# A change to a kernel

A Trainium2 kernel in raw Bass. Each change is traced through the code before it is run; then its result is given, and at the end why.

## The inputs

From the reference program:

~~~python
D_MODEL = 1024
BATCH = 1
SEQ = 512
DEPTH = 2
N_MIXERS = 2
N_NSA_LAYERS = (DEPTH + N_MIXERS - 1) // N_MIXERS
N_SSD_LAYERS = DEPTH // N_MIXERS
NSA_HEADS = 16
NSA_HEAD_DIM = 64
NSA_KV_GROUPS = 4
NSA_HEADS_PER_GROUP = NSA_HEADS // NSA_KV_GROUPS
COMP_BLOCK = 32
COMP_STRIDE = 16
COMP_HIDDEN = 256
SEL_BLOCK = 64
N_SELECT = 16
N_LOCAL_BLOCKS = 2
WINDOW = 512
N_BRANCHES = 3
WIN_Q_BLOCK = 128
SEL_Q_BLOCK = 16
NSA_Q_DIM = NSA_HEADS * NSA_HEAD_DIM
NSA_KV_DIM = NSA_KV_GROUPS * NSA_HEAD_DIM
NSA_PROJ_DIM = NSA_Q_DIM + 2 * N_BRANCHES * NSA_KV_DIM + NSA_HEADS * N_BRANCHES
SSD_EXPAND = 2
SSD_D_INNER = SSD_EXPAND * D_MODEL
SSD_HEAD_DIM = 64
SSD_HEADS = SSD_D_INNER // SSD_HEAD_DIM
SSD_GROUPS = 4
SSD_STATE = 128
SSD_CONV = 4
SSD_CHUNK = 128
SSD_CONV_DIM = SSD_D_INNER + 2 * SSD_GROUPS * SSD_STATE
SSD_PROJ_DIM = SSD_D_INNER + SSD_CONV_DIM + SSD_HEADS
FFN_HIDDEN = 2816
FFN_CONV = 3
RMS_EPS = 1e-6
NEG_INF = -1e30
SEL_FORCE = 1e9
DEPTH_2 = 1
CHUNK = 64
def setup_inputs(seed=0):
    out = dict(first_inputs(seed))
    for name, value in second_inputs(seed + 1).items():
        if name != "x":
            out[name + "_2"] = value
    return out
def setup_inputs(seed=0):
    import zlib
    import numpy as np
    out = dict(_drawn_inputs(seed))
    spreads = {}
    factors = {'ssd_conv_b': 3.601, 'ssd_d': 3.685, 'ada_b_2': 3.679, 'norm_gains_2': 8.0}
    for name, (base, spread) in spreads.items():
        noise = np.random.default_rng([zlib.crc32(name.encode()), seed]).standard_normal(out[name].shape)
        drawn = base * np.exp(spread * noise) if base else spread * noise
        out[name] = __import__('jax').numpy.asarray(drawn.astype(out[name].dtype))
    for name, factor in factors.items():
        out[name] = (out[name] * factor).astype(out[name].dtype)
    return out
~~~

## The kernel

This version passes the check below. Parts that the changes do not touch are left out, as marked.

~~~python
from contextlib import ExitStack
import numpy as np
import concourse.bass as bass
from concourse import mybir
F32 = mybir.dt.float32
F32R = mybir.dt.float32r
ALU = mybir.AluOpType
ACT = mybir.ActivationFunctionType
AX = mybir.AxisListType
P = 128
S = 512
NT = S // P
D = 1024
KD = D // P
FH = 2816
KF = FH // P
# ... lines 17 to 23 left out
NZ = 16
# ... lines 25 to 31 left out
IN_RING = (0, 1, 6, 7, 2, 3)
OUT_BANKS = {"CONV_OUT": (0, 1, 6, 7, 0, 1, 2, 3), "SSD_OUT": (7, 3, 6, 1, 0, 1, 2, 3)}
HELD = 4
# ... lines 35 to 37 left out
SLOTS = 4
RAWS = 3
# ... lines 40 to 47 left out
START, TILES, PARTS, FIRST = {}, {}, {}, {}
PANELS, PLACE, AT = [], [], {}
def order_of(name, n, parts, lead):
    held = HELD if name in SEAMS else 0
    order = [(t, p) for p in range(len(parts)) for t in range(lead)]
# ... lines 53 to 55 left out
SEAMS = ["NSA_OUT", "DOWN1", "SSD_OUT", "DOWN2", "CONV_OUT", "DOWN3"]
_at8 = _at22 = 0
for _name, _n, _parts, _lead in PHASES:
    START[_name], TILES[_name], PARTS[_name], FIRST[_name] = len(PANELS), _n, _parts, _lead
    for _t, _p in order_of(_name, _n, _parts, _lead):
        AT[_name, _t, _p] = len(PANELS)
# ... lines 62 to 64 left out
        else:
            PANELS.append(("w8", _at8 + _t * len(_parts) + _p, 0, NARROW.get((_name, _t), 8)))
    if _parts is THIRDS:
        _at22 += _n
# ... lines 69 to 103 stand in the diff
SG3 = 2 * KF
GATE_PANEL, DT_PANEL = AT["NSA_IN", 8, 0], AT["SSD_IN", CH, 0]
def panel(name, t, p=0):
# ... lines 107 to 113 left out
def cols_of(half):
    return slice(half * S // 2, (half + 1) * S // 2)
# ... lines 116 to 118 left out
_n = 0
for _name, _k in OPERANDS:
    XT[_name] = _n
    _n += _k
EV, MV = {}, {}
_n = 0
for _name, _k in [("NSA_IN", 17), ("UP1", 44), ("SSD_IN", 41), ("UP2", 44), ("CONV_IN", 24), ("UP3", 44)]:
    EV[_name] = _n
    _n += _k
MV = {_name: 8 * _n for _n, _name in enumerate(SEAMS)}
HV = {_name: HELD * _n for _n, _name in enumerate(SEAMS)}
RES = {_name: 16 * _n for _n, _name in enumerate(SEAMS)}
# ... lines 131 to 135 left out
HEAD, TAIL = 0, 1
# ... lines 137 to 148 left out
MADE = {"CONV_IN": 2 * KF + NZ, "UP3": 2 * KF + NZ + 3 * KD}
# ... lines 150 to 156 left out
_n = 0
for _name, _k in PARAMS:
# ... lines 159 to 171 left out
USERS, TURN_AT, PACK_AT, SCORE_AT = [], {}, {}, {}
# ... lines 173 to 199 left out
        self.eng, self.sem, self.n, self.off = eng, sem, 0, 0
# ... lines 201 to 204 left out
    def wait(self, value=None):
        self.eng.wait_ge(self.sem, self.n + self.off if value is None else value)
def build(nc, w8, w22, xT, params, heads, w_cmp, w_ada, out):
    with ExitStack() as ctx:
        def sem(name):
            return ctx.enter_context(nc.semaphore(name))
        base = [16512]
        def sb(name, shape, dt=F32, at=None):
            size = 4 * int(np.prod(shape[1:]))
            size = (size + 31) // 32 * 32
            if at is None:
                at = base[0]
                base[0] += size
            assert at + size <= 229344, (name, at + size)
            t = nc.alloc_sbuf_tensor_at(name, shape, dt, offset=at)
            where[name] = at
            return t
        where = {}
        h = sb("h", [P, KD, S])
        raw = [sb(f"raw{k}", [P, D]) for k in range(RAWS)]
        whi = [sb(f"whi{k}", [P, D], F32R) for k in range(SLOTS)]
        wlo = [sb(f"wlo{k}", [P, D], F32R) for k in range(SLOTS)]
# ... lines 227 to 239 left out
        def at(kb):
            return arena + int(kb * 1024)
        xhi = sb("xhi", [P, KD, S], F32R, at(0))
        xlo = sb("xlo", [P, KD, S], F32R, at(16))
# ... lines 244 to 253 left out
        WIN = 32
# ... lines 255 to 319 left out
        t_hi = sb("t_hi", [P, 4, 4, S // 2], F32R, at(48))
# ... lines 321 to 324 left out
            + [at(32 + 2 * k) for k in range(6)]
        hid_f = [sb(f"hid_f{k}", [P, S], F32, hid_at[k]) for k in range(KF)]
# ... lines 327 to 334 stand in the diff
        cum_rows = nc.dram_tensor("cum_rows", (NT, SH, P), F32, kind="Internal").ap()
        exp_rows = nc.dram_tensor("exp_rows", (NT, SH, P), F32, kind="Internal").ap()
        bank = [ctx.enter_context(nc.psum_tensor(f"bank{k}", [P, 512], F32)) for k in range(8)]
        stat_ps, bc_ps = bank[5], bank[4]
        s_raw = [sem(f"raw_landed{k}") for k in range(RAWS + 1)]
# ... lines 340 to 348 left out
        s_pe = sem("panels_multiplied")
        s_ev = sem("in_tiles_taken")
# ... lines 351 to 373 left out
        s_sg = sem("gates_silu")
        s_hid = sem("hidden_made")
# ... lines 376 to 447 left out
        s_tlo = sem("operand_sums_lo")
        s_wsum = sem("weight_sums_made")
# ... lines 450 to 457 stand in the diff
        block = ctx.enter_context(nc.Block())
        def segs(U):
# ... lines 460 to 473 left out
        def out_done(eng, s):
            if s % 4 == 3:
                eng.wait_ge(s_xt, XT["NSA_OUT"] + s // 4 + 1)
# ... lines 477 to 483 left out
        def gates_of(t):
            at_ = 24 * (t // 4) + 3 * (t % 4)
# ... lines 486 to 492 left out
        def in_ring_left(before, name):
            last = {IN_RING[c % 6]: c for c in range(TILES[before])}
            return [[(s_ev, EV[before] + last[out_bank(name, t)] + 1)] for t in range(8)]
        def out_banks_left(name):
            last = {out_bank(name, t): t for t in range(8)}
            return [[(s_m, MV[name] + last[b] + 1)] if b in last else [] for b in IN_RING]
        def pair_bank(n, role):
            return bank[IN_RING[(3, 0)[n % 2] + "XYZ".index(role)]]
        def half_of(role_bank):
            return role_bank[:, 0:S // 2]
# ... lines 503 to 515 stand in the diff
                return two
# ... lines 517 to 526 stand in the diff
            return (bank[7], bank[3])[half] if q in ON_PE else stat_ps
        def bc_bank(q):
            return bank[2] if q in ON_PE else bc_ps
        @block.sync
        def _(sp):
            sp.dma_start(par[:, 0:64], params[:, 0:64]).then_inc(s_gain, 16)
            def load(g):
# ... lines 534 to 542 stand in the diff
                    sp.wait_ge(s_raw[k], 16 * RAW_NTH[g])
                panel_of = (w8 if src == "w8" else w22)[at_][:, off * P:(off + nb) * P]
                sp.dma_start(raw[k][:, 0:nb * P], panel_of).then_inc(s_raw[k], 16)
            def load_ada(n):
                if n >= ADA_RING:
                    sp.wait_ge(s_ada_w[n % ADA_RING], 16 * (n // ADA_RING))
                    sp.wait_ge(s_ada_k, n - ADA_RING + 1)
                sp.dma_start(ada_w[:, n % ADA_RING, :], w_ada[n // KD, n % KD])\
                    .then_inc(s_ada_w[n % ADA_RING], 16)
            def load_tokens(j):
                sp.dma_start(h[:, j, :], xT[:, j, :]).then_inc(s_x[j], 16)
            def store_rows(rows, tile, made, n):
                sp.wait_ge(made, 1)
                sp.dma_start(rows.rearrange("c h t -> h c t"), tile[:, :, :]).then_inc(s_stored, 16)
                sp.wait_ge(s_stored, 16 * n)
# ... lines 558 to 607 left out
            at_ = RES["DOWN3"]
# ... lines 609 to 619 left out
        def _(pool):
# ... lines 621 to 642 left out
            def add_update(name, half, js=range(KD)):
                for j in js:
                    pool.wait_ge(s_add, RES[name] + KD * half + j + 1)
                    hs = cols_of(half)
                    pool.tensor_tensor(h[:, j, hs], tmp[:, j % 2, hs], h[:, j, hs], ALU.add).then_inc(s_h, 1)
            pool.wait_ge(s_sq, 1)
            pool.memset(vz[:, :, :, :], 0.0).then_inc(s_vz, 1)
# ... lines 650 to 655 stand in the diff
                pool.wait_ge(s_stk, G - 4 + 1)
                pool.tensor_tensor(state[:, hs, :], state[:, hs, :],
                                   acs[:, 2, c, hs].unsqueeze(2).to_broadcast([P, 8, HD]),
                                   ALU.mult).then_inc(s_sm, 1)
            def decay_x(G):
                c, hs = G // 4, slice(8 * (G % 4) + (4 if G >= 4 else 0), 8 * (G % 4) + 8)
# ... lines 662 to 677 left out
                if 4 <= G - 1 < 4 * (NT - 1):
                    decay_state(G - 1)
# ... lines 680 to 702 stand in the diff
        def _(pe):
            def token_sums(to, src, half, first, last):
                for t in tiles_of(half):
                    mm = pe.matmul(to[:, t:t + 1], src[:, t * P:(t + 1) * P], ones[:, 0:1],
                                   start=first and t == tiles_of(half)[0], stop=last, skip_group_check=True)
# ... lines 708 to 743 left out
            def product(bk, g, kb, k, last, hi, lo, tok=slice(0, S), split=False):
                w = g % SLOTS
                cols = slice(kb * P, (kb + 1) * P)
                x_hi = hi(k, tok) if callable(hi) else hi[:, k, tok]
                x_lo = lo(k, tok) if callable(lo) else lo[:, k, tok]
# ... lines 749 to 797 stand in the diff
                    mm = pe.matmul(bk[cg, :], w_dt[:, kb, :], h[:, kb, :], start=kb < 4, stop=kb >= KD - 4)
                return mm
            def project_in(name, q, freed, between=(), in_head=(), third=None):
                def tile_free(t):
                    pe.wait_ge(s_lo, made(panel(name, t)))
                    if t >= 6:
                        pe.wait_ge(s_ev, EV[name] + t - 6 + 1)
# ... lines 805 to 807 left out
                def lead(half, tiles, hooks=()):
                    for kb in range(KD):
                        pe.wait_ge(s_xt, XT[name] + KD * half + kb + 1)
                        for t in tiles:
# ... lines 812 to 814 left out
                            if half == TAIL and kb == KD - 1:
                                mm.then_inc(s_pe, 1)
# ... lines 817 to 819 left out
                first = 4 if third else 3
                lead(HEAD, (0, 1, 2), in_head)
                if third:
                    lead(HEAD, (3,), third)
# ... lines 824 to 830 stand in the diff
                    tile_free(t)
                    if panel(name, t) == DT_PANEL:
                        dt_tile(in_bank(t)).then_inc(s_pe, 1)
                        continue
                    for kb in range(KD):
                        if q is not None and t == first + 1 and kb == 2:
# ... lines 837 to 840 left out
                    mm.then_inc(s_pe, 1)
            def project_out(name, hi, lo, q, freed, skip=0, only=None, ada=None, between=(), in_tail=()):
# ... lines 843 to 874 left out
                off, nb = parts[0]
# ... lines 876 to 884 left out
                for p in range(1, len(parts)):
                    off, nb = parts[p]
# ... lines 887 to 895 left out
                held = range(TILES[name] - HELD, TILES[name])
# ... lines 897 to 945 left out
            for c in range(V_FIRST, V_FIRST + 4):
                pe.wait_ge(s_lo, c + 1)
                w = c % SLOTS
                for kk in range(2):
                    k = 2 * (c - V_FIRST) + kk
                    cols = slice(kk * S, (kk + 1) * S)
# ... lines 952 to 958 left out
            def compress_in(kv):
# ... lines 960 to 963 left out
                for hh in range(2):
                    for m in range(16):
                        at_ = (m % 8) * (WIN + 2) + m // 8
# ... lines 967 to 1229 left out
            def shifted_seam(q, post, out_name, in_name, hi, lo, freed, ada=None):
# ... lines 1231 to 1235 left out
                def spread_tail():
                    pe.wait_ge(s_hid, MADE[in_name] + KD)
# ... lines 1238 to 1241 left out
                           third=[((3, j - 5), step(sums_shifted, q, TAIL, j)) for j in range(5, 8)]
                           + [((3, 5), spread_tail)])
            shifted_seam(Q_CONV_PRE, Q_F2_POST, "DOWN2", "CONV_IN", hid_hi, hid_lo, in_ring_left("UP2", "DOWN2"),
# ... lines 1245 to 1252 stand in the diff
        @block.scalar
        def _(act):
            chain = Chain(act, s_act)
            def weight_hi(g):
# ... lines 1257 to 1259 left out
                if g in (GATE_PANEL, DT_PANEL):
                    act.activation(small[:, 14:15], par[:, 0:1], ACT.Copy).then_inc(s_hi, 1)
# ... lines 1262 to 1269 stand in the diff
            def stats_root(q, half=None):
                act.wait_ge(s_stat, NORM[q, half])
                act.activation(root[:, few(half)], stat_bank(q, half)[:, few(half)], ACT.Sqrt, scale=1.0 / D,
                               bias=eps).then_inc(s_sqrt, 1)
            def stats_keep(q):
                act.wait_ge(s_bc, NORM[q, None])
                act.activation(rstd_b[:, :], bc_ps[:, :], ACT.Copy).then_inc(s_rb, 1)
            def square(src, j, used, used_at):
                if j >= 2:
                    act.wait_ge(used, used_at + max(1, j - 2))
                act.activation(sqr[:, j % 2, :], src, ACT.Square).then_inc(s_sa, 1)
# ... lines 1281 to 1332 left out
            def ffn_up(name, layer, hidden_before, q):
                st, ev = START[name], EV[name]
# ... lines 1335 to 1636 left out
            st = START["CONV_IN"]
            for c in range(24):
                weight_hi(st + c + SLOTS)
                if c >= 16:
                    act.wait_ge(s_hid, MADE["CONV_IN"] + 2 * KD + c - 16 + 1)
                    act.activation(yc_hi[:, c - 16, :], cyt[:, c % 2, :], ACT.Copy).then_inc(s_xh, 1)
# ... lines 1643 to 1665 stand in the diff
                act.activation(t_hi[:, t, :, :], t_f[:, t, :, :], ACT.Copy).then_inc(s_thi, 1)
            def hidden_hi(k):
                act.wait_ge(s_hid, base_t + k + 1)
                hid_hi_free(act, k)
                act.activation(hid_hi_last(k, slice(0, S)), hid_f[k][:, :].rearrange("p (a n) -> p a n", a=2),
# ... lines 1671 to 1720 stand in the diff
                    weight_hi(START["DOWN3"] + 2)
                if k == 17:
                    weight_hi(START["DOWN3"] + 3)
            project_out("DOWN3", m_last, Q_F3_POST)
            for k in range(HELD):
                take_tail("DOWN3", m_last, k)
            stats_root(Q_F3_POST, TAIL)
        @block.vector
        def _(dve):
            chain = Chain(dve, s_dve)
            def weight_lo(g):
                if g >= TOTAL:
                    return
                n = PANELS[g][3] * P
                if g in (GATE_PANEL, DT_PANEL):
                    to, gain0 = (w_gate, 0) if g == GATE_PANEL else (w_dt, 32)
                    dve.wait_ge(s_raw[RAW_OF[g]], 16 * (RAW_NTH[g] + 1))
                    dve.tensor_tensor(to[:, :, :], raw[RAW_OF[g]][:, 0:n].rearrange("p (k f) -> p k f", k=KD),
                                      par[:, COL["gains"] + gain0:COL["gains"] + gain0 + KD].unsqueeze(2)
                                      .to_broadcast([P, KD, n // KD]), ALU.mult).then_inc(s_lo, 1)
                    return
                dve.wait_ge(s_hi, made(g))
                dve.tensor_tensor(wlo[g % SLOTS][:, 0:n], raw[RAW_OF[g]][:, 0:n],
                                  whi[g % SLOTS][:, 0:n].bitcast(F32), ALU.subtract).then_inc(s_lo, 1)
# ... lines 1745 to 1766 left out
            def square_sums(squared, added, panel_after=None):
                for j in range(1, KD):
# ... lines 1769 to 1771 left out
                    first = sqr[:, 0, :] if j == 1 else ssum[:, :]
# ... lines 1773 to 1777 left out
            def plain_seam(before, m, q, post_gain, name, pre_gain, squared, added):
# ... lines 1779 to 1782 left out
                first = START[name]
# ... lines 1784 to 2279 left out
            def shifted_seam(before, m, post, post_gain, name, q, f, scaled_x, ring=True):
# ... lines 2281 to 2298 left out
                first = START[name]
# ... lines 2300 to 2332 left out
            st, ev = START["CONV_IN"], EV["CONV_IN"]
# ... lines 2334 to 2368 left out
            st, ev = START["UP3"], EV["UP3"]
            shift = 3 * KD
            def operand_sum(t):
                if t == 0:
                    chain(dve.tensor_tensor(bdiff[:, :], mod[:, shift + 4:shift + 8], mod[:, shift:shift + 4],
                                            ALU.subtract))
                    dve.tensor_tensor(t_f[:, 0, :, :], mt[:, 0:4, cols_of(TAIL)], mt[:, 0:4, cols_of(HEAD)],
                                      ALU.subtract).then_inc(s_tsum, 1)
# ... lines 2377 to 2381 left out
                for k in range(4):
                    in0 = mt[:, 4 + k, cols_of(HEAD if t == 3 else TAIL)]
                    in1 = {1: t_f[:, 0, k, :], 2: mt[:, k, cols_of(TAIL)], 3: t_f[:, 1, k, :]}[t]
                    bias = bdiff[:, k:k + 1] if t == 2 else mod[:, shift + 4 + k:shift + 5 + k]
                    dve.scalar_tensor_tensor(out=t_f[:, t, k, :], in0=in0, scalar=bias, in1=in1,
                                             op0=ALU.add, op1=ALU.subtract).then_inc(s_tsum, 1)
            def sums_lo(t):
# ... lines 2389 to 2472 stand in the diff
                    weight_lo(START["DOWN3"] + 2)
                if k == 17:
                    weight_lo(START["DOWN3"] + 3)
            project_out("DOWN3", m_last, Q_F3_POST)
            for k in range(HELD - 1):
                tail_square("DOWN3", m_last, k)
# ... lines 2479 to 2482 left out
            dve.wait_ge(s_h, RES["DOWN3"] + KD)
            tok = cols_of(TAIL)
            for j in range(KD):
                if j >= 2 and j % 2 == 0:
                    dve.wait_ge(s_h, RES["DOWN3"] + KD + j // 2)
# ... lines 2488 to 2495 left out
def pack(inputs):
# ... lines 2497 to 2520 left out
    order = np.concatenate([np.arange(di, di + 1024), np.arange(di)])
# ... lines 2522 to 2535 left out
    def cols(a):
# ... lines 2537 to 2568 left out
~~~

## The check

Each version is built for the chip and then run in the instruction-level simulator with its race detector on. The run must end, and the outputs must be finite and agree with the reference within bounds. A version can fail by a data race, a semaphore race, a deadlock, NaN or inf, wrong values, a read of memory that it has not written, or a refusal by the build. The simulator fills memory that was never written with NaN and refuses most reads of bytes that still belong to an earlier tile. The race detector takes semaphore waits and drains, with what follows from them, as order. Queue order serves between TensorE's matmuls and transposes, except in the row-tile case below; on another engine it does not order a compute instruction's write after an earlier compute instruction's read, whatever the distance. It also counts as data races, when nothing orders them, two engines on one PSUM bank and 32-partition quadrant, reads included; two matmuls from different row tiles of one tiling mode into one bank and quadrant; and two Pool instructions in which different Q7 cores both read or both write the same 16 partitions, the cores being counted from each operand's start partition. A wait on an engine's compute instruction covers its earlier compute instructions. Most reads of SBUF or PSUM bytes last written under another tensor's name are refused, padding included.

## Change 1, to the kernel above

~~~diff
--- before.py
+++ after.py
@@ -69,35 +69,47 @@
     else:
         _at8 += _n * len(_parts)
 TOTAL = len(PANELS)
-CLASSIC = 8
-PAIR0 = START["UP3"] + CLASSIC
-PAIRS = (TILES["UP3"] - CLASSIC) // 2
-PAIRED = range(PAIR0, PAIR0 + 2 * PAIRS)
-GATE, RISE = 0, 1
-ORDER_P = ("P1", "P6", "P5", "P7", "P2", "P4", "P3")
+CLASSIC = {"UP3": 8}
+PAIR0 = {name: START[name] + c for name, c in CLASSIC.items()}
+PAIRS = {name: (TILES[name] - c) // 2 for name, c in CLASSIC.items()}
+PAIRED = {PAIR0[name] + g: (name, g // 2, g % 2) for name in CLASSIC for g in range(2 * PAIRS[name])}
+PAIRS_BEFORE, _n = {}, 0
+for _name in CLASSIC:
+    PAIRS_BEFORE[_name] = _n
+    _n += PAIRS[_name]
 UNITS = ("A11", "S21", "A12", "S34", "A22")
 UNIT_PLACE = {"A11": (0, 0, 4), "S21": (1, 0, 8), "A12": (0, 4, 4), "S34": (2, 0, 8), "A22": (3, 0, 4)}
-UNIT_LAST = {"A11": "P1", "S21": "P5", "A12": "P2", "S34": "P3", "A22": "P4"}
+UNIT_LAST = {"A11": "P1", "S21": "P6", "A12": "P2", "S34": "P3", "A22": "P4"}
 P_WEIGHTS = {"P1": ("A11", 0), "P6": ("S21", 0), "P5": ("S21", 4), "P7": ("S34", 0), "P2": ("A12", 0),
              "P4": ("A22", 0), "P3": ("S34", 4)}
-def product_done(n, name):
-    return 7 * n + ORDER_P.index(name) + 1
-def unit_made(n, name):
-    return 5 * n + UNITS.index(name) + 1
-def slot_of(place):
-    return (PAIR0 + place) % SLOTS
+def products_of(name):
+    order = [(0, "P1")]
+    for n in range(PAIRS[name]):
+        order += [(n, p) for p in ("P5", "P6", "P2", "P7")]
+        order += [(n + 1, "P1")] if n + 1 < PAIRS[name] else []
+        order += [(n, "P4"), (n, "P3")]
+    return order
+PRODUCT = {(_name, *_np): 7 * PAIRS_BEFORE[_name] + _k + 1
+           for _name in CLASSIC for _k, _np in enumerate(products_of(_name))}
+def pair_made(name, n):
+    return PAIRS_BEFORE[name] + n + 1
+def unit_made(name, n, unit):
+    return 5 * (PAIRS_BEFORE[name] + n) + UNITS.index(unit) + 1
+def sums_done(name, n, k):
+    return 4 * (PAIRS_BEFORE[name] + n) + k
+def slot_of(name, place):
+    return (PAIR0[name] + place) % SLOTS
 def made(g):
-    return g + 1 if g < PAIR0 else g + 1 - len(PAIRED)
+    return sum(1 for k in range(g + 1) if k not in PAIRED)
 RAW_OF, RAW_NTH, RAW_BEFORE = {}, {}, {}
-_held, _uses = {}, [0] * (RAWS + 1)
+_held, _uses, _k, _base = {}, [0] * (RAWS + 1), -1, 0
 for _g in range(TOTAL):
     if _g in PAIRED:
-        _k = (_g - PAIR0) % (RAWS + 1)
-        _k = _k if _k == RAWS else (PAIR0 + _k) % RAWS
-    elif _g >= PAIR0:
-        _k = (PAIR0 + (_g - PAIRED[-1] - 1) % RAWS) % RAWS
+        _name, _pair, _row = PAIRED[_g]
+        _base = (_k + 1) % RAWS if _g == PAIR0[_name] else _base
+        _k = RAWS if (2 * _pair + _row) % (RAWS + 1) == RAWS else (_base + (2 * _pair + _row) % (RAWS + 1)) % RAWS
     else:
-        _k = _g % RAWS
+        _k = _base if _g - 1 in PAIRED else (_k + 1) % RAWS
     RAW_OF[_g], RAW_NTH[_g], RAW_BEFORE[_g] = _k, _uses[_k], _held.get(_k)
     _held[_k], _uses[_k] = _g, _uses[_k] + 1
 N8, N22 = _at8, _at22
@@ -327,8 +339,8 @@
         hid_l = [sb(f"hid_l{k}", [P, S], F32R, hid_at[k]) for k in range(KF)]
         wsum = sb("wsum", [P, 4, S], F32, at(112))
         raw.append(sb("raw_more", [P, D], F32, at(120)))
-        first_p = sb("first_p", [P, 2, S // 2], F32, at(124))
-        part_u = sb("part_u", [P, 2, S // 2], F32, at(126))
+        u2 = sb("u2", [P, 2, S // 2], F32, at(124))
+        u3 = sb("u3", [P, S // 2], F32, at(126))
         c12 = sb("c12", [P, S // 2], F32, at(128))
         bdiff = sb("bdiff", [P, 4], F32, at(129.25))
         silu_, rise = tmp[:, 0, :], tmp[:, 1, :]
@@ -450,8 +462,12 @@
         s_uhi = sem("pair_units_hi_made")
         s_ulo = sem("pair_units_lo_made")
         s_prod = sem("pair_products_made")
-        s_p1 = sem("first_products_kept")
-        s_part = sem("pair_parts_added")
+        s_seed = sem("first_products_copied")
+        s_u2 = sem("second_sums_kept")
+        s_u3 = sem("third_sums_kept")
+        s_c22 = sem("corner_tails_added")
+        s_c12 = sem("gate_tails_added")
+        s_hh = sem("hidden_heads_made")
         def col(name, k=0, rows=P):
             c = COL[name] + k
             return par[0:rows, c:c + 1]
@@ -503,13 +519,10 @@
         def hid_hi_last(k, tok):
             if k < 4:
                 two = (xhi, xlo)[k // 2][:, 2 * (k % 2):2 * (k % 2) + 2, S // 2:S]
-            elif k < 10:
-                t = (1, 0, 2)[(k - 4) // 2]
-                two = t_hi[:, t, 2 * (k % 2):2 * (k % 2) + 2, :]
-            elif k < 14:
-                two = (xhi, xlo)[(k - 10) // 2][:, 2 * (k % 2):2 * (k % 2) + 2, 0:S // 2]
+            elif k < 8:
+                two = (xhi, xlo)[(k - 4) // 2][:, 2 * (k % 2):2 * (k % 2) + 2, 0:S // 2]
             elif k < 16:
-                two = t_hi[:, 3, 2 * (k % 2):2 * (k % 2) + 2, :]
+                two = t_hi[:, (k - 8) // 2, 2 * (k % 2):2 * (k % 2) + 2, :]
             else:
                 two = (xhi[:, 4 + k - 16, :] if k < 20 else xlo[:, 4 + k - 20, :]).rearrange("p (a n) -> p a n", a=2)
             if tok == slice(0, S):
@@ -517,10 +530,10 @@
             return two[:, tok.start // (S // 2), :]
         def hid_hi_free(eng, k):
             if k < 4:
-                eng.wait_ge(s_pe, made(PAIR0 - 1))
+                eng.wait_ge(s_pe, made(PAIR0["UP3"] - 1))
             else:
-                last = "P6 P6 P5 P5 P7 P7 P1 P1 P1 P1 P4 P4".split()[k - 4] if k < 16 else "P3"
-                eng.wait_ge(s_prod, product_done(PAIRS - 1, last))
+                last = "P1 P1 P1 P1 P5 P5 P6 P6 P7 P7 P4 P4".split()[k - 4] if k < 16 else "P3"
+                eng.wait_ge(s_prod, PRODUCT["UP3", PAIRS["UP3"] - 1, last])
         def hid_lo_last(k, tok):
             return hid_l[k][:, tok]
         def stat_bank(q, half):
@@ -534,9 +547,9 @@
                 src, at_, off, nb = PANELS[g]
                 k, held = RAW_OF[g], RAW_BEFORE[g]
                 if held in PAIRED:
-                    n = (held - PAIR0) // 2
-                    sp.wait_ge(s_ulo, unit_made(n, "A22" if (held - PAIR0) % 2 else "A12"))
-                    sp.wait_ge(s_wsum, 4 * n + (3 if (held - PAIR0) % 2 else 4))
+                    name, n, row = PAIRED[held]
+                    sp.wait_ge(s_ulo, unit_made(name, n, "A22" if row else "A12"))
+                    sp.wait_ge(s_wsum, sums_done(name, n, 3 if row else 4))
                 elif held is not None:
                     sp.wait_ge(s_lo, made(held))
                 if held is not None:
@@ -650,6 +663,23 @@
             for name in ("NSA_OUT", "DOWN1"):
                 add_update(name, HEAD)
                 add_update(name, TAIL)
+            def weight_sums(name):
+                for n in range(PAIRS[name]):
+                    gate = PAIR0[name] + 2 * n
+                    a1, a2 = raw[RAW_OF[gate]], raw[RAW_OF[gate + 1]]
+                    s2, s1, s3, s4 = (wsum[:, k, :] for k in range(4))
+                    for g in (gate, gate + 1):
+                        pool.wait_ge(s_raw[RAW_OF[g]], 16 * (RAW_NTH[g] + 1))
+                    if n:
+                        pool.wait_ge(s_ulo, unit_made(name, n - 1, "S21"))
+                    pool.tensor_tensor(s1, a2[:, 0:S], a2[:, S:2 * S], ALU.add).then_inc(s_wsum, 1)
+                    pool.wait_ge(s_wsum, sums_done(name, n, 1))
+                    pool.tensor_tensor(s2, s1, a1[:, 0:S], ALU.subtract).then_inc(s_wsum, 1)
+                    if n:
+                        pool.wait_ge(s_ulo, unit_made(name, n - 1, "S34"))
+                    pool.tensor_tensor(s3, a1[:, 0:S], a2[:, 0:S], ALU.subtract).then_inc(s_wsum, 1)
+                    pool.wait_ge(s_wsum, sums_done(name, n, 2))
+                    pool.tensor_tensor(s4, a1[:, S:2 * S], s2, ALU.subtract).then_inc(s_wsum, 1)
             def decay_state(G):
                 c, hs = G // 4, slice(8 * (G % 4), 8 * (G % 4) + 8)
                 pool.wait_ge(s_y, 2 * G + 2)
@@ -680,23 +710,7 @@
             for name in ("SSD_OUT", "DOWN2", "CONV_OUT"):
                 add_update(name, HEAD)
                 add_update(name, TAIL)
-            for n in range(PAIRS):
-                gate, rise_ = PAIR0 + 2 * n, PAIR0 + 2 * n + 1
-                a11, a12 = raw[RAW_OF[gate]][:, 0:S], raw[RAW_OF[gate]][:, S:2 * S]
-                a21, a22 = raw[RAW_OF[rise_]][:, 0:S], raw[RAW_OF[rise_]][:, S:2 * S]
-                s2, s1, s3, s4 = (wsum[:, k, :] for k in range(4))
-                pool.wait_ge(s_raw[RAW_OF[gate]], 16 * (RAW_NTH[gate] + 1))
-                pool.wait_ge(s_raw[RAW_OF[rise_]], 16 * (RAW_NTH[rise_] + 1))
-                if n:
-                    pool.wait_ge(s_ulo, unit_made(n - 1, "S21"))
-                pool.tensor_tensor(s1, a21, a22, ALU.add).then_inc(s_wsum, 1)
-                pool.wait_ge(s_wsum, 4 * n + 1)
-                pool.tensor_tensor(s2, s1, a11, ALU.subtract).then_inc(s_wsum, 1)
-                if n:
-                    pool.wait_ge(s_ulo, unit_made(n - 1, "S34"))
-                pool.tensor_tensor(s3, a11, a21, ALU.subtract).then_inc(s_wsum, 1)
-                pool.wait_ge(s_wsum, 4 * n + 2)
-                pool.tensor_tensor(s4, a12, s2, ALU.subtract).then_inc(s_wsum, 1)
+            weight_sums("UP3")
             add_update("DOWN3", HEAD)
             add_update("DOWN3", TAIL, range(0, KD, 2))
         @block.tensor
@@ -749,49 +763,51 @@
                 pe.matmul(bk[:, tok], whi[w][:, cols], x_hi, start=k == 0, stop=False, skip_group_check=split)
                 pe.matmul(bk[:, tok], whi[w][:, cols], x_lo, start=False, stop=False, skip_group_check=split)
                 return pe.matmul(bk[:, tok], wlo[w][:, cols], x_hi, start=False, stop=last, skip_group_check=split)
-            def pair_product(n, name, role):
-                unit, at_ = P_WEIGHTS[name]
+            def pair_product(name, n, what, role):
+                unit, at_ = P_WEIGHTS[what]
                 place, k0, _ = UNIT_PLACE[unit]
-                w = slot_of(place)
-                pe.wait_ge(s_ulo, unit_made(n, unit))
+                w = slot_of(name, place)
+                pe.wait_ge(s_ulo, unit_made(name, n, unit))
                 to = half_of(pair_bank(n, role))
-                begins, ends = name in ("P1", "P6", "P5"), name in ("P2", "P4", "P3")
                 for kb in range(4):
                     cols = slice((k0 + at_ + kb) * P, (k0 + at_ + kb + 1) * P)
-                    if name in ("P1", "P2", "P3"):
+                    if what in ("P1", "P2", "P3"):
                         k, tok = {"P1": (kb, cols_of(HEAD)), "P2": (4 + kb, cols_of(HEAD)),
-                                  "P3": (4 + kb, cols_of(TAIL))}[name]
+                                  "P3": (4 + kb, cols_of(TAIL))}[what]
                         x_hi, x_lo = xhi[:, k, tok], xlo[:, k, tok]
                     else:
-                        t = {"P5": 0, "P6": 1, "P7": 2, "P4": 3}[name]
+                        t = ("P5", "P6", "P7", "P4").index(what)
                         x_hi, x_lo = t_hi[:, t, kb, :], t_lo[:, t, kb, :]
-                    pe.matmul(to, whi[w][:, cols], x_hi, start=begins and kb == 0, stop=False, skip_group_check=True)
+                    pe.matmul(to, whi[w][:, cols], x_hi, start=what in ("P1", "P5") and kb == 0, stop=False,
+                              skip_group_check=True)
                     pe.matmul(to, whi[w][:, cols], x_lo, start=False, stop=False, skip_group_check=True)
-                    mm = pe.matmul(to, wlo[w][:, cols], x_hi, start=False, stop=ends and kb == 3,
-                                   skip_group_check=True)
+                    mm = pe.matmul(to, wlo[w][:, cols], x_hi, start=False,
+                                   stop=what in ("P2", "P4", "P3") and kb == 3, skip_group_check=True)
                 mm.then_inc(s_prod, 1)
             def pairs_up3():
-                pe.wait_ge(s_tlo, 4)
-                for n in range(PAIRS):
+                def first(n):
                     if n < 2:
                         pe.wait_ge(s_ev, EV["UP3"] + (6, 8)[n])
                     else:
-                        pe.wait_ge(s_sg, SG3 + CLASSIC // 2 + 2 * (n - 2) + 1)
-                    pair_product(n, "P1", "X")
+                        pe.wait_ge(s_sg, SG3 + CLASSIC["UP3"] // 2 + 2 * (n - 2) + 1)
+                    pair_product("UP3", n, "P1", "X")
+                pe.wait_ge(s_tlo, 4)
+                first(0)
+                for n in range(PAIRS["UP3"]):
                     if n >= 2:
-                        pe.wait_ge(s_part, 5 * (n - 2) + 4)
-                    pair_product(n, "P6", "Y")
-                    if n >= 2:
-                        pe.wait_ge(s_part, 5 * (n - 2) + 5)
-                    pair_product(n, "P5", "Z")
-                    pe.wait_ge(s_part, 5 * n + 1)
-                    pair_product(n, "P7", "Y")
-                    pe.wait_ge(s_p1, n + 1)
-                    pair_product(n, "P2", "X")
-                    pe.wait_ge(s_part, 5 * n + 2)
-                    pair_product(n, "P4", "Y")
-                    pe.wait_ge(s_part, 5 * n + 3)
-                    pair_product(n, "P3", "Z")
+                        pe.wait_ge(s_c12, pair_made("UP3", n - 2))
+                    pair_product("UP3", n, "P5", "Z")
+                    pe.wait_ge(s_seed, pair_made("UP3", n))
+                    pair_product("UP3", n, "P6", "Y")
+                    pair_product("UP3", n, "P2", "X")
+                    pe.wait_ge(s_u2, pair_made("UP3", n))
+                    pair_product("UP3", n, "P7", "Y")
+                    if n + 1 < PAIRS["UP3"]:
+                        first(n + 1)
+                    pe.wait_ge(s_u3, pair_made("UP3", n))
+                    pair_product("UP3", n, "P4", "Y")
+                    pe.wait_ge(s_c22, pair_made("UP3", n))
+                    pair_product("UP3", n, "P3", "Z")
             def dt_tile(bk):
                 for kb in range(KD):
                     cg = slice(SH * (kb % 4), SH * (kb % 4) + SH)
@@ -824,7 +840,7 @@
                 lead(TAIL, (0, 1, 2))
                 if third:
                     lead(TAIL, (3,))
-                for t in range(first, CLASSIC if name == "UP3" else TILES[name]):
+                for t in range(first, CLASSIC.get(name, TILES[name])):
                     for (tile, _), extra in between:
                         if tile == t:
                             extra()
@@ -1245,8 +1261,9 @@
                          ada=ADA_HALF)
             shifted_seam(Q_F3_PRE, Q_CONV_POST, "CONV_OUT", "UP3", yc_hi, yc_lo, in_ring_left("CONV_IN", "CONV_OUT"))
             pairs_up3()
-            pairs_left = [[(s_part, 5 * (PAIRS - 2) + 4)], [(s_part, 5 * (PAIRS - 2) + 5)],
-                          [(s_sg, SG3 + CLASSIC // 2 + 2 * (PAIRS - 1) + 1)], [(s_part, 5 * (PAIRS - 1) + 4)]]
+            last = PAIRS["UP3"] - 1
+            pairs_left = [[(s_hh, pair_made("UP3", last - 1))], [(s_c12, pair_made("UP3", last - 1))],
+                          [(s_sg, SG3 + CLASSIC["UP3"] // 2 + 2 * last + 1)], [(s_hh, pair_made("UP3", last))]]
             project_out("DOWN3", hid_hi_last, hid_lo_last, Q_F3_POST, pairs_left)
             sums_after(Q_F3_POST, TAIL)
             spread_after(Q_F3_POST, TAIL, "DOWN3")
@@ -1262,8 +1279,9 @@
                     return
                 act.wait_ge(s_raw[RAW_OF[g]], 16 * (RAW_NTH[g] + 1))
                 if g - SLOTS in PAIRED:
-                    place = (g - PAIR0) % SLOTS
-                    act.wait_ge(s_prod, product_done(PAIRS - 1, ("P2", "P5", "P3", "P4")[place]))
+                    name = PAIRED[g - SLOTS][0]
+                    place = (g - PAIR0[name]) % SLOTS
+                    act.wait_ge(s_prod, PRODUCT[name, PAIRS[name] - 1, ("P2", "P6", "P3", "P4")[place]])
                 elif g >= SLOTS:
                     act.wait_ge(s_pe, made(g - SLOTS))
                 act.activation(whi[g % SLOTS][:, 0:n], raw[RAW_OF[g]][:, 0:n], ACT.Copy).then_inc(s_hi, 1)
@@ -1643,23 +1661,22 @@
             project_out("CONV_OUT", m_conv, Q_CONV_POST)
             shifted_seam("CONV_OUT", "UP3", m_conv, Q_CONV_POST, Q_F3_PRE, 3, lambda j: mt[:, j, :])
             base_t = MADE["UP3"] + 2 * KD
-            def unit_hi(n, unit):
-                if n >= PAIRS:
+            def unit_hi(name, n, unit):
+                if n >= PAIRS[name]:
                     return
                 place, k0, nb = UNIT_PLACE[unit]
-                w, cols = slot_of(place), slice(k0 * P, (k0 + nb) * P)
+                w, cols = slot_of(name, place), slice(k0 * P, (k0 + nb) * P)
                 if unit in ("S21", "S34"):
-                    act.wait_ge(s_wsum, 4 * n + (2 if unit == "S21" else 4))
-                    src = wsum[:, (0 if unit == "S21" else 2):(2 if unit == "S21" else 4), :]\
-                        .rearrange("p a n -> p (a n)")
+                    act.wait_ge(s_wsum, sums_done(name, n, 2 if unit == "S21" else 4))
+                    src = wsum[:, (0 if unit == "S21" else 2):(2 if unit == "S21" else 4), :]                        .rearrange("p a n -> p (a n)")
                 else:
-                    g = PAIR0 + 2 * n + (unit == "A22")
+                    g = PAIR0[name] + 2 * n + (unit == "A22")
                     act.wait_ge(s_raw[RAW_OF[g]], 16 * (RAW_NTH[g] + 1))
                     src = raw[RAW_OF[g]][:, 0:S] if unit == "A11" else raw[RAW_OF[g]][:, S:2 * S]
                 if n:
-                    act.wait_ge(s_prod, product_done(n - 1, UNIT_LAST[unit]))
+                    act.wait_ge(s_prod, PRODUCT[name, n - 1, UNIT_LAST[unit]])
                 else:
-                    act.wait_ge(s_pe, made(PAIR0 - SLOTS + place))
+                    act.wait_ge(s_pe, made(PAIR0[name] - SLOTS + place))
                 act.activation(whi[w][:, cols], src, ACT.Copy).then_inc(s_uhi, 1)
             def sums_hi(t):
                 act.wait_ge(s_tsum, (1, 5, 9, 13)[t])
@@ -1671,50 +1688,70 @@
                                ACT.Copy).then_inc(s_xh, 1)
             def pair_silu(n, half):
                 if half == HEAD:
-                    act.wait_ge(s_prod, product_done(n, "P2"))
-                    act.wait_ge(s_hid, base_t + CLASSIC // 2 + n)
+                    act.wait_ge(s_prod, PRODUCT["UP3", n, "P2"])
+                    if n:
+                        act.wait_ge(s_hh, pair_made("UP3", n - 1))
                     act.activation(silu_[:, cols_of(HEAD)], half_of(pair_bank(n, "X")), ACT.Silu).then_inc(s_sg, 1)
                 else:
-                    act.wait_ge(s_part, 5 * n + 5)
+                    act.wait_ge(s_c12, pair_made("UP3", n))
+                    act.wait_ge(s_hid, base_t + CLASSIC["UP3"] // 2 + n)
                     act.activation(silu_[:, cols_of(TAIL)], c12[:, :], ACT.Silu).then_inc(s_sg, 1)
-            for c in range(CLASSIC):
+            def seed(n):
+                act.wait_ge(s_prod, PRODUCT["UP3", n, "P1"])
+                if n < 2:
+                    act.wait_ge(s_ev, EV["UP3"] + (6, 8)[n])
+                else:
+                    act.wait_ge(s_hh, pair_made("UP3", n - 2))
+                act.activation(half_of(pair_bank(n, "Y")), half_of(pair_bank(n, "X")), ACT.Copy).then_inc(s_seed, 1)
+            def keep_u2(n):
+                act.wait_ge(s_prod, PRODUCT["UP3", n, "P6"])
+                if n >= 2:
+                    act.wait_ge(s_c12, pair_made("UP3", n - 2))
+                act.activation(u2[:, n % 2, :], half_of(pair_bank(n, "Y")), ACT.Copy).then_inc(s_u2, 1)
+            def keep_u3(n):
+                act.wait_ge(s_prod, PRODUCT["UP3", n, "P7"])
+                if n:
+                    act.wait_ge(s_c22, pair_made("UP3", n - 1))
+                act.activation(u3[:, :], half_of(pair_bank(n, "Y")), ACT.Copy).then_inc(s_u3, 1)
+            for c in range(CLASSIC["UP3"]):
                 if c % 2 == 0:
-                    act.wait_ge(s_pe, START["UP3"] + c + 1)
+                    act.wait_ge(s_pe, made(START["UP3"] + c))
                     if c >= 2:
                         act.wait_ge(s_hid, base_t + c // 2)
                     act.activation(silu_, in_bank(c)[:, :], ACT.Silu).then_inc(s_sg, 1)
-                if c < CLASSIC - SLOTS:
+                if c < CLASSIC["UP3"] - SLOTS:
                     weight_hi(START["UP3"] + c + SLOTS)
                     sums_hi(c)
-                elif c == CLASSIC - SLOTS:
-                    unit_hi(0, "A11")
-                elif c == CLASSIC - SLOTS + 1:
-                    unit_hi(0, "S21")
-                    unit_hi(0, "A12")
-            for n in range(PAIRS):
-                unit_hi(n, "S34")
+                elif c == CLASSIC["UP3"] - SLOTS:
+                    unit_hi("UP3", 0, "A11")
+                elif c == CLASSIC["UP3"] - SLOTS + 1:
+                    unit_hi("UP3", 0, "S21")
+                    unit_hi("UP3", 0, "A12")
+            seed(0)
+            for n in range(PAIRS["UP3"]):
+                unit_hi("UP3", n, "S34")
                 if n:
                     pair_silu(n - 1, TAIL)
-                act.wait_ge(s_prod, product_done(n, "P1"))
-                if n >= 2:
-                    act.wait_ge(s_part, 5 * (n - 2) + 4)
-                act.activation(first_p[:, n % 2, :], half_of(pair_bank(n, "X")), ACT.Copy).then_inc(s_p1, 1)
-                unit_hi(n, "A22")
-                unit_hi(n + 1, "A11")
-                unit_hi(n + 1, "S21")
-                if 1 <= n < 5:
-                    hidden_hi(n - 1)
-                if n == PAIRS - 1:
+                unit_hi("UP3", n, "A22")
+                unit_hi("UP3", n + 1, "A11")
+                keep_u2(n)
+                unit_hi("UP3", n + 1, "S21")
+                pair_silu(n, HEAD)
+                unit_hi("UP3", n + 1, "A12")
+                if 4 <= n < 8:
+                    hidden_hi(n - 4)
+                if n == PAIRS["UP3"] - 1:
                     for k in range(4, 8):
                         hidden_hi(k)
-                unit_hi(n + 1, "A12")
-                pair_silu(n, HEAD)
+                keep_u3(n)
+                if n + 1 < PAIRS["UP3"]:
+                    seed(n + 1)
             weight_hi(START["DOWN3"])
             hidden_hi(8)
             weight_hi(START["DOWN3"] + 1)
             hidden_hi(9)
             hidden_hi(10)
-            pair_silu(PAIRS - 1, TAIL)
+            pair_silu(PAIRS["UP3"] - 1, TAIL)
             for k in range(11, KF):
                 hidden_hi(k)
                 if k == 13:
@@ -2389,84 +2426,89 @@
                 dve.wait_ge(s_thi, t + 1)
                 dve.tensor_tensor(t_lo[:, t, :, :], t_f[:, t, :, :], t_hi[:, t, :, :].bitcast(F32), ALU.subtract)\
                     .then_inc(s_tlo, 1)
-            def unit_lo(n, unit):
-                if n >= PAIRS:
+            def unit_lo(name, n, unit):
+                if n >= PAIRS[name]:
                     return
                 place, k0, nb = UNIT_PLACE[unit]
-                w, cols = slot_of(place), slice(k0 * P, (k0 + nb) * P)
+                w, cols = slot_of(name, place), slice(k0 * P, (k0 + nb) * P)
                 if unit in ("S21", "S34"):
-                    src = wsum[:, (0 if unit == "S21" else 2):(2 if unit == "S21" else 4), :]\
-                        .rearrange("p a n -> p (a n)")
+                    src = wsum[:, (0 if unit == "S21" else 2):(2 if unit == "S21" else 4), :]                        .rearrange("p a n -> p (a n)")
                 else:
-                    g = PAIR0 + 2 * n + (unit == "A22")
+                    g = PAIR0[name] + 2 * n + (unit == "A22")
                     src = raw[RAW_OF[g]][:, 0:S] if unit == "A11" else raw[RAW_OF[g]][:, S:2 * S]
-                dve.wait_ge(s_uhi, unit_made(n, unit))
-                dve.tensor_tensor(wlo[w][:, cols], src, whi[w][:, cols].bitcast(F32), ALU.subtract)\
-                    .then_inc(s_ulo, 1)
+                dve.wait_ge(s_uhi, unit_made(name, n, unit))
+                dve.tensor_tensor(wlo[w][:, cols], src, whi[w][:, cols].bitcast(F32), ALU.subtract)                    .then_inc(s_ulo, 1)
             def hidden_lo(k):
                 dve.wait_ge(s_xh, XT["DOWN3"] + 1 + k)
                 dve.tensor_tensor(hid_l[k][:, :].rearrange("p (a n) -> p a n", a=2),
                                   hid_f[k][:, :].rearrange("p (a n) -> p a n", a=2),
                                   hid_hi_last(k, slice(0, S)).bitcast(F32), ALU.subtract).then_inc(s_xt, 1)
-            def part(n, k, out_, role, name, with_):
-                dve.wait_ge(s_prod, product_done(n, name))
-                dve.tensor_tensor(out_, half_of(pair_bank(n, role)), with_, ALU.add).then_inc(s_part, 1)
-            def pair_hidden(n):
-                dve.wait_ge(s_sg, SG3 + CLASSIC // 2 + 2 * n + 2)
-                dve.wait_ge(s_part, 5 * n + 4)
-                dve.tensor_tensor(hid_f[CLASSIC // 2 + n][:, :], rise, silu_, ALU.mult).then_inc(s_hid, 1)
+            def gate_tail(n):
+                dve.wait_ge(s_prod, PRODUCT["UP3", n, "P3"])
+                if n:
+                    dve.wait_ge(s_sg, SG3 + CLASSIC["UP3"] // 2 + 2 * n)
+                dve.tensor_tensor(c12[:, :], half_of(pair_bank(n, "Z")), u2[:, n % 2, :], ALU.add).then_inc(s_c12, 1)
+            def corner_tail(n):
+                dve.wait_ge(s_u3, pair_made("UP3", n))
+                dve.tensor_tensor(rise[:, cols_of(TAIL)], half_of(pair_bank(n, "Z")), u3[:, :], ALU.add)                    .then_inc(s_c22, 1)
+            def hidden_head(n):
+                dve.wait_ge(s_prod, PRODUCT["UP3", n, "P4"])
+                dve.wait_ge(s_sg, SG3 + CLASSIC["UP3"] // 2 + 2 * n + 1)
+                dve.tensor_tensor(hid_f[CLASSIC["UP3"] // 2 + n][:, cols_of(HEAD)], half_of(pair_bank(n, "Y")),
+                                  silu_[:, cols_of(HEAD)], ALU.mult).then_inc(s_hh, 1)
+            def hidden_tail(n):
+                dve.wait_ge(s_sg, SG3 + CLASSIC["UP3"] // 2 + 2 * n + 2)
+                dve.wait_ge(s_c22, pair_made("UP3", n))
+                dve.tensor_tensor(hid_f[CLASSIC["UP3"] // 2 + n][:, cols_of(TAIL)], rise[:, cols_of(TAIL)],
+                                  silu_[:, cols_of(TAIL)], ALU.mult).then_inc(s_hid, 1)
             operand_sum(0)
-            for c in range(CLASSIC):
+            for c in range(CLASSIC["UP3"]):
                 if c % 2 == 0:
                     dve.wait_ge(s_sg, SG3 + c // 2 + 1)
                     dve.sem_inc(s_ev, 1)
                 else:
-                    dve.wait_ge(s_pe, st + c + 1)
+                    dve.wait_ge(s_pe, made(st + c))
                     dve.tensor_tensor(hid_f[c // 2][:, :], in_bank(c)[:, :], silu_, ALU.mult).then_inc(s_hid, 1)
                     dve.wait_ge(s_hid, MADE["UP3"] + 2 * KD + c // 2 + 1)
                     dve.sem_inc(s_ev, 1)
-                if c < CLASSIC - SLOTS:
+                if c < CLASSIC["UP3"] - SLOTS:
                     weight_lo(st + c + SLOTS)
                     if c < 3:
                         operand_sum(c + 1)
-                elif c == CLASSIC - SLOTS:
+                elif c == CLASSIC["UP3"] - SLOTS:
                     sums_lo(0)
                     sums_lo(1)
-                    unit_lo(0, "A11")
-                elif c == CLASSIC - SLOTS + 1:
+                    unit_lo("UP3", 0, "A11")
+                elif c == CLASSIC["UP3"] - SLOTS + 1:
                     sums_lo(2)
                     sums_lo(3)
-                    unit_lo(0, "S21")
-                    unit_lo(0, "A12")
-            for n in range(PAIRS):
+                    unit_lo("UP3", 0, "S21")
+                    unit_lo("UP3", 0, "A12")
+            for n in range(PAIRS["UP3"]):
                 if n:
-                    part(n - 1, 5, c12[:, :], "Z", "P3", part_u[:, 0, :])
-                unit_lo(n, "S34")
+                    gate_tail(n - 1)
+                unit_lo("UP3", n, "S34")
                 if n:
-                    pair_hidden(n - 1)
-                dve.wait_ge(s_p1, n + 1)
-                part(n, 1, part_u[:, 0, :], "Y", "P6", first_p[:, n % 2, :])
-                unit_lo(n, "A22")
-                unit_lo(n + 1, "A11")
-                if 1 <= n < 5:
-                    hidden_lo(n - 1)
-                part(n, 2, part_u[:, 1, :], "Y", "P7", first_p[:, n % 2, :])
-                dve.wait_ge(s_part, 5 * n + 2)
-                part(n, 3, rise[:, cols_of(TAIL)], "Z", "P5", part_u[:, 1, :])
-                unit_lo(n + 1, "S21")
-                unit_lo(n + 1, "A12")
-                if n == PAIRS - 1:
+                    hidden_tail(n - 1)
+                unit_lo("UP3", n, "A22")
+                unit_lo("UP3", n + 1, "A11")
+                if 4 <= n < 8:
+                    hidden_lo(n - 4)
+                unit_lo("UP3", n + 1, "S21")
+                unit_lo("UP3", n + 1, "A12")
+                if n == PAIRS["UP3"] - 1:
                     for k in range(4, 7):
                         hidden_lo(k)
-                    weight_lo(START["DOWN3"])
-                part(n, 4, rise[:, cols_of(HEAD)], "Y", "P4", first_p[:, n % 2, :])
+                corner_tail(n)
+                hidden_head(n)
+            weight_lo(START["DOWN3"])
             hidden_lo(7)
+            gate_tail(PAIRS["UP3"] - 1)
             hidden_lo(8)
-            part(PAIRS - 1, 5, c12[:, :], "Z", "P3", part_u[:, 0, :])
             weight_lo(START["DOWN3"] + 1)
             hidden_lo(9)
             hidden_lo(10)
-            pair_hidden(PAIRS - 1)
+            hidden_tail(PAIRS["UP3"] - 1)
             for k in range(11, KF):
                 hidden_lo(k)
                 if k == 13:
~~~

### Trace

1. The diff, hunk by hunk.
 - Tables: `CLASSIC`, `PAIR0`, `PAIRS`, `PAIRED` become dicts. The product order becomes P1(0), then per pair P5, P6, P2, P7, P1(n+1), P4, P3. `UNIT_LAST["S21"]` becomes P6. `made` and `RAW_OF` are rewritten.
 - Buffers: `first_p` and `part_u` give way to `u2` (2 KiB at 124) and `u3` (1 KiB at 126).
 - Semaphores: `s_p1` and `s_part` go; `s_seed`, `s_u2`, `s_u3`, `s_c22`, `s_c12`, `s_hh` arrive.
 - `hid_hi_last` and `hid_hi_free`: storage and release of hidden tiles 4 to 15.
 - SP and Pool: renamed counts, and `weight_sums` becomes a function.
 - TensorE: only P1 and P5 start a group; new waits; P1(n+1) is hoisted.
 - `pairs_left` and the ScalarE `weight_hi` take new release points.
 - ScalarE: `seed` (PSUM to PSUM), `keep_u2`, `keep_u3`; changed waits in `pair_silu`.
 - VectorE: `gate_tail`, `corner_tail`, `hidden_head`, `hidden_tail` replace `part` and `pair_hidden`.

2. Algebra. Y holds P1 (seeded), +P6 = U2, +P7 = U3, +P4 = C21. Z holds P5, and C22 = Z + u3 is read before P3 is added; then C12 = Z + u2. X is P1 + P2 = C11. `operand_sum(3)` has the sign that makes P4 additive. The sums agree with the Winograd form.

3. Does P6 with `start=False` add to the ScalarE seed? The Trainium skill's PSUM page says that ScalarE writes leave `has_written` alone, so the bit must already be set. For even n, Y is `IN_RING[4]` = bank 2, last written by classic tile 4. For odd n it is bank 1, last written by tile 7. Both come after the split leads (tiles 0 to 3). Each tile ends with its columns' bits set, and only X and Z see a later `start`. The bits stay set and the seed is added to.

4. Counters. `products_of` gives P1(0)=1, P5(0)=2, P6(0)=3, P2(0)=4, P7(0)=5, P1(1)=6, P4(0)=7, P3(0)=8, and `pairs_up3` issues in that order. For the last pair, n=17, no P1 follows and the count closes at 126. The units run A11, S21, A12, then S34, A22 on both ScalarE and VectorE, which matches `unit_made`. S21 serves P5 and then P6, so its last product is indeed P6.

5. Banks between engines. `seed(n)` reads X after P1 and writes Y after `s_hh` of n-2, or EV+6 / EV+8 for the first two. P6 and P2 follow `s_seed`; P7 follows `s_u2`; P4 follows `s_u3`; P3 follows `s_c22`. P5(n) follows `s_c12` of n-2, and P1(n) follows the head silu of n-2 at SG3+4+2(n-2)+1. Each reader waits for its product. These close.

6. `u2`, `u3`, `c12`. `keep_u2(n)` waits for `s_c12` of n-2 on its half; `keep_u3(n)` waits for `s_c22` of n-1. `gate_tail(n)` waits for SG3+4+2n, the tail silu of n-1. All three are protected from early overwrite.

7. `silu_` in `tmp[:, 0, :]`. Who reads its head half before the first pair writes it? In the classic loop ScalarE writes all of `silu_` at c=6. VectorE at c=7 runs `in_bank(c)[:, :], silu_, ALU.mult`, reading both halves, and its increment takes `s_hid` to base_t+4. The replaced `pair_silu` head waited for `base_t + CLASSIC // 2 + n`, which is base_t+4 at n=0. The new head waits only for `PRODUCT["UP3", n, "P2"]`, with `s_hh` under `if n:`. So at n=0 there is only `s_prod >= 4`.

8. Does P2(0) follow the c=7 read by another path? `pairs_up3` first waits for `s_tlo` 4, made at c=5. `first(0)` waits for EV+6, which is c=0 to 5; tile 7 is EV+8. P5 and P6 need S21(0), and P2 needs A12(0); `unit_lo` makes both at c=5 (`CLASSIC["UP3"] - SLOTS + 1`). `s_seed` comes from `seed(0)`, which again waits for EV+6. The EV+8 wait sits in `first(1)`, issued after P7(0), therefore behind P2(0). No VectorE event from c=7 on reaches P2(0).

9. Do ScalarE's earlier waits cover it? After `seed(0)`, whose wait step 8 has, the queue holds these before head(0):
 - `unit_hi` S34(0): wsum 4 and `s_pe`.
 - A22(0): raw and `s_pe` for tile 7, the multiply by TensorE and not the VectorE read.
 - A11(1): raw and P1(0).
 - `keep_u2(0)`: P6(0).
 - S21(1): wsum 6 and P6(0).

 For wsum 6, Pool's s1(1) waits for `s_ulo` of S21(0), made at c=5. The wait for S34(0) comes only before s3(1), the seventh sum. The raw panel for pair 1's gate takes the slot of panel PAIR0-1, whose `weight_lo` is at c=3; its rise panel takes `raw_more`. In the printed load, neither needs anything from c=7. The last `s_hid` wait on ScalarE is at c=6, base_t+3. So the ScalarE write of `silu_[:, cols_of(HEAD)]` for pair 0 and the VectorE read of `silu_` at c=7 have no order in the printed lines. SP lines outside `load` are left out and are not assumed to add one.

10. The tail half at n=0. `pair_silu(0, TAIL)` waits for base_t+4 and `s_c12`, so it is ordered. For n≥1 the head waits for `s_hh` of n-1, whose VectorE instruction follows earlier reads on that engine. The gap belongs to pair 0 alone.

11. Deadlock. `corner_tail(n)` needs u3(n), which needs P7(n), whose S34(n) is made earlier in the same VectorE trip. `gate_tail(n-1)` needs P3(n-1), released by the preceding `corner_tail`. ScalarE's `seed(n+1)` needs P1(n+1), which PE issues before it waits for `s_u3(n)`; that was signalled already. In the tail, hidden tiles 4 to 7 take x heads after the last P1. No cycle appears.

12. Hidden tile storage. Tiles 8 to 15 take `t_hi` pairs 0 to 3, released by P5, P6, P7, P4 in that order, which matches the reads in `pair_product`. This is consistent.

13. Weighing. The values and counts agree, and nothing hangs. What remains is an unordered write after read on `silu_` at the first pair, between ScalarE and VectorE. In time, TensorE runs P1, P5, P6 and P2 before the write, so values would probably survive. A detector that takes only waits as order should still report it. The forecast is a data race at the first head silu.

Verdict before the run: it fails with a data race (chance of passing: 7 in 100).

### Result

The version failed with a data race.

~~~text
RaceCondition: Single-core race (core 0)
WRITE(tmp_64) without proper synchronization with prior op READ(tmp_64) which is DVE instruction #2101, but this WRITE is only synchronized with DVE instructions through #2100.
Prior Instruction I-22237 : DVE TensorTensor wait:S[panels_multiplied]>=262 out=[dt.float32@hid_f3_160_set:[[512, 128], [1, 512]]] in=[dt.float32@bank1_set:[[512, 128], [1, 512]], dt.float32@tmp_64_set:[[1024, 128], [1, 512]]] op=AluOpType.mult  update:S[hidden_made]++1
Current Instruction I-17483 : ACT Activation wait:S[pair_products_made]>=4 out=[dt.float32@tmp_64_set:[[1024, 128], [1, 256]]] in=[dt.float32@bank7_set:[[512, 128], [1, 256]], 0, 1, 0] func=ActivationFunctionType.Silu  update:S[gates_silu]++1
~~~

## Trying a fix

Step 9: `hid_f3` is the c=7 read, through `tmp_64`; the ACT write waits only `pair_products_made` >= 4. Restore base_t+4 for n=0. Same slip on VectorE: `corner_tail(n)` overwrites `rise` without waiting for `hidden_tail(n-1)`; the deleted `s_part` wait covered it, and `s_hid` supplies it.

~~~diff
--- before.py
+++ after.py
@@ -1692,4 +1692,6 @@
                     if n:
                         act.wait_ge(s_hh, pair_made("UP3", n - 1))
+                    else:
+                        act.wait_ge(s_hid, base_t + CLASSIC["UP3"] // 2)
                     act.activation(silu_[:, cols_of(HEAD)], half_of(pair_bank(n, "X")), ACT.Silu).then_inc(s_sg, 1)
                 else:
@@ -2451,4 +2453,5 @@
             def corner_tail(n):
                 dve.wait_ge(s_u3, pair_made("UP3", n))
+                dve.wait_ge(s_hid, MADE["UP3"] + 2 * KD + CLASSIC["UP3"] // 2 + n)
                 dve.tensor_tensor(rise[:, cols_of(TAIL)], half_of(pair_bank(n, "Z")), u3[:, :], ALU.add)                    .then_inc(s_c22, 1)
             def hidden_head(n):
~~~

The first wait counts the c=7 multiply, which VectorE reaches without pair 0's head silu. The second counts base_t+4+n, raised by `hidden_tail(n-1)` earlier in the same queue, so neither adds a cycle. No count or buffer changes. The remaining risk is a fault behind the first message, in left-out users of the storage now given to `u3` or in the DOWN3 bank releases; the printed orders there close. Chance of passing: 84 in 100.

The patched version passed the check.

The pass confirms that both waits together satisfy the simulator's check; the patched version was not run on a chip. The patch cures the fault and keeps the split into halves. The `corner_tail` wait was not tried alone, so its need is not proven. The forecast's "raised by `hidden_tail(n-1)`" holds for n≥1; at n=0 the c=7 multiply raises base_t+4, for which VectorE has already waited. The `corner_tail` wait answers the check's rule for one engine's queue; nothing here shows that a chip would meet a fault there.

## Why change 1 failed

The rule that decides the case comes from the check: semaphore waits and drains, with what follows from them, order two engines. Before the change, the head silu's own `s_hid` wait at n=0 protected the classic read of `silu_`.

The likely second gap, not run alone, rests on the check's other rule: outside TensorE, queue order does not order a compute instruction's write after an earlier compute instruction's read. VectorE's own wait for `s_part`, 5n+2, before the old write of `rise` protected that tail half.

On a chip the reported hazard is real, since the Trainium skill's architecture page calls unsynced access by two engines a hazard. Four products precede the write, so whether it would strike is not run.

The trace in hindsight. Steps 7 to 9 decided it: the lost base_t+4 wait, and no path from c=7 to P2(0).

Step 13 is too narrow: "What remains is an unordered write after read on `silu_`". `corner_tail(n)` for n≥1 also rewrites the tail of `rise` after `hidden_tail(n-1)` reads it. Its `s_u3` traces through P7 to S34(n), whose `unit_lo` comes before that read. Step 6 checked `u2`, `u3` and `c12` and left `rise` out. The patched version adds a wait there, and no run shows that half failing by itself.

Step 9 leaves unprinted SP lines open; the message settles that they add no order. The pass settles step 3's seeded accumulation for the simulator only.

To carry over. When a block with several waits is rewritten and a wait is replaced by one under `if n:`, or dropped, check for the first trip which earlier phase still reads the buffer. On every trip, do the same for each buffer that compute instructions of one engine other than TensorE read and then rewrite, as this check does not take queue order there for a compute write after a compute read.
